# A change to a kernel

A Trainium2 kernel in raw Bass. Each change is traced through the code before it is run; then its result is given, and at the end why.

## The inputs

From the reference program:

~~~python
D_MODEL = 1024
BATCH = 1
SEQ = 512
DEPTH = 1
CHUNK = 64
N_META = 16
Q_BLOCK = 128
ROPE_THETA = 10000.0
EPS = 1e-6
NEG_INF = -1e30
BIG_ID = 2 ** 30
DIFF_HEADS = 4
DIFF_HEAD_DIM = 64
DIFF_V_DIM = 2 * DIFF_HEAD_DIM
DIFF_QK_WIDTH = DIFF_HEADS * 2 * DIFF_HEAD_DIM
DIFF_WIDTH = DIFF_HEADS * DIFF_V_DIM
FOX_HEADS = 8
FOX_HEAD_DIM = 64
FOX_WIDTH = FOX_HEADS * FOX_HEAD_DIM
DQ_OFF = 0
DK_OFF = DQ_OFF + DIFF_QK_WIDTH
DV_OFF = DK_OFF + DIFF_QK_WIDTH
FQ_OFF = DV_OFF + DIFF_WIDTH
FK_OFF = FQ_OFF + FOX_WIDTH
FV_OFF = FK_OFF + FOX_WIDTH
FF_OFF = FV_OFF + FOX_WIDTH
GA_OFF = FF_OFF + FOX_HEADS
GB_OFF = GA_OFF + D_MODEL
IN_COLS = GB_OFF + D_MODEL
PEER_HEADS = 8
PEER_N_KEYS = 128
PEER_N_EXPERTS = PEER_N_KEYS * PEER_N_KEYS
PEER_KEY_DIM = 256
PEER_HALF = PEER_KEY_DIM // 2
PEER_TOPK = 16
PEER_TOKEN_BLOCK = 256
kernel_name = "hybrid_diff_fox_peer_block"
_drawn_inputs = setup_inputs
def setup_inputs(seed: int = 0) -> dict:
    key = jax.random.key(seed)
    ks = jax.random.split(key, 20)
    f32 = jnp.float32
    nrm = lambda k, shape, s: jax.random.normal(k, shape, f32) * s
    gain = lambda k, shape: 1.0 + 0.05 * jax.random.normal(k, shape, f32)
    return {
        "x": jax.random.normal(ks[0], (BATCH, SEQ, D_MODEL), f32),
        "meta_tokens": nrm(ks[1], (N_META, D_MODEL), 1.0),
        "norm_mix_g": gain(ks[2], (DEPTH, D_MODEL)),
        "w_in": nrm(ks[3], (DEPTH, D_MODEL, IN_COLS), D_MODEL ** -0.5),
        "b_gate": nrm(ks[4], (DEPTH, 2 * D_MODEL), 0.02),
        "b_forget": 3.0 + nrm(ks[5], (DEPTH, FOX_HEADS), 0.1),
        "diff_qnorm_g": gain(ks[6], (DEPTH, DIFF_HEAD_DIM)),
        "diff_knorm_g": gain(ks[7], (DEPTH, DIFF_HEAD_DIM)),
        "diff_lambda": nrm(ks[8], (DEPTH, 4, DIFF_HEAD_DIM), 0.1),
        "diff_subln_g": gain(ks[9], (DEPTH, DIFF_V_DIM)),
        "fox_qnorm_g": gain(ks[10], (DEPTH, FOX_HEAD_DIM)),
        "fox_knorm_g": gain(ks[11], (DEPTH, FOX_HEAD_DIM)),
        "w_branch_diff": nrm(ks[12], (DEPTH, DIFF_WIDTH, D_MODEL), DIFF_WIDTH ** -0.5),
        "w_branch_fox": nrm(ks[13], (DEPTH, FOX_WIDTH, D_MODEL), FOX_WIDTH ** -0.5),
        "w_out": nrm(ks[14], (DEPTH, D_MODEL, D_MODEL), D_MODEL ** -0.5),
        "norm_ffn_g": gain(ks[15], (DEPTH, D_MODEL)),
        "peer_w_q": nrm(ks[16], (DEPTH, D_MODEL, PEER_HEADS * PEER_KEY_DIM), D_MODEL ** -0.5),
        "peer_subkeys": nrm(ks[17], (DEPTH, PEER_HEADS, 2, PEER_N_KEYS, PEER_HALF), PEER_HALF ** -0.5),
        "peer_u": nrm(ks[18], (DEPTH, PEER_N_EXPERTS, D_MODEL), D_MODEL ** -0.5),
        "peer_v": nrm(ks[19], (DEPTH, PEER_N_EXPERTS, D_MODEL), 0.5),
    }
def setup_inputs(seed=0):
    import zlib
    import numpy as np
    out = dict(_drawn_inputs(seed))
    spreads = {}
    factors = {'b_gate': 3.981, 'fox_qnorm_g': 2.925, 'fox_knorm_g': 2.909}
    for name, (base, spread) in spreads.items():
        noise = np.random.default_rng([zlib.crc32(name.encode()), seed]).standard_normal(out[name].shape)
        drawn = base * np.exp(spread * noise) if base else spread * noise
        out[name] = __import__('jax').numpy.asarray(drawn.astype(out[name].dtype))
    for name, factor in factors.items():
        out[name] = (out[name] * factor).astype(out[name].dtype)
    return out
~~~

## The kernel

This version passes the check below. Parts that the changes do not touch are left out, as marked.

~~~python
from contextlib import ExitStack
import concourse.bass as bass
from concourse import mybir
ALU = mybir.AluOpType
ACT = mybir.ActivationFunctionType
AX = mybir.AxisListType
F32 = mybir.dt.float32
BF16 = mybir.dt.bfloat16
U32 = mybir.dt.uint32
P = 128
D = 1024
KD = D // P
SEQ = 512
N_META = 16
NT = SEQ // P
KEYS = SEQ + N_META
# ... lines 17 to 20 left out
DH, DV, DPAIRS = 64, 128, 4
N_DIFF, N_FOX = 4, 8
W = 512
DQ, DK, DVO, FQ, FK, FV = (i * W for i in range(6))
# ... lines 25 to 61 stand in the diff
        ident_bf = sb("ident_bf", [P, P], BF16)
        mask_bf = sb("mask_bf", [P, 2, P], BF16)
        small = sb("small", [P, K_W])
# ... lines 65 to 73 left out
        ss = sb("ss", [P, 8])
        std = sb("std", [P, 8])
        rstd = sb("rstd", [P, 8])
# ... lines 77 to 91 stand in the diff
        qraw = work[:, 1536:2048]
        qA = work[:, 2048:2560]
# ... lines 94 to 97 left out
        tg = work[:, 0:2048].rearrange("p (n w) -> p n w", n=4)
        merged = work[:, 2048:3072]
# ... lines 100 to 106 stand in the diff
        cand = work[:, 2816:3072]
        hot = work[:, 3072:3584].rearrange("p (h k a) -> p h k a", h=2, k=TOPK)
        decL = [work[0:16, 0:W].rearrange("p (h q) -> p h q", h=4),
                work[0:16, 5632:5632 + W].rearrange("p (h q) -> p h q", h=4)]
        def routing(at, dt, *dims):
            n = 1
            for d in dims:
                n *= d
            v = work[:, at:at + n] if dt is F32 else work[:, at:at + n].bitcast(dt)
            names = "abc"[:len(dims)]
            return v.rearrange(f"p ({' '.join(names)}) -> p {' '.join(names)}", **dict(zip(names, dims)))
        top = routing(5120, F32, 2 * PH, TOPK)
        topi = routing(5376, U32, 2 * PH, TOPK)
        topf = routing(5632, F32, 2 * PH, TOPK)
        best = routing(5888, F32, PH, TOPK)
# ... lines 122 to 139 stand in the diff
        act_step = sem("act_step")
        setup = sem("setup")
        iota_ready = sem("iota_ready")
# ... lines 143 to 145 left out
        xn_ready = sem("xn_ready")
# ... lines 147 to 181 left out
        h2_ready = sem("h2_ready")
        h2T_psum = sem("h2T_psum")
        h2T_ready = sem("h2T_ready")
        pq_copied = sem("pq_copied")
        pqT_psum = sem("pqT_psum")
        pqT_copied = sem("pqT_copied")
        key_scores = sem("key_scores")
        keys_taken = sem("keys_taken")
# ... lines 190 to 203 stand in the diff
        tiles = [(s * P, P) for s in range(NT)] + [(SEQ, N_META)]
        NKT = len(tiles)
# ... lines 206 to 211 left out
        cost = {"kv": 20, "kT": 4, "forget": 8, "q": 8, "qT": 3, "unit": 5, "heads_out": 5, "gate": 7, "yT": 2,
                "branch": 4, "merge": 5, "out": 7, "h2": 4, "h2T": 3, "pq": 7, "keys": 9, "route": 8}
# ... lines 214 to 237 stand in the diff
            first_chunk[key] = len(all_chunks)
            all_chunks.extend(v[:, k:k + WK, c0:c0 + W] for k in range(0, k_tiles, WK))
# ... lines 240 to 252 left out
        def group_done(k_tiles, *key):
            return first_chunk[key] + k_tiles // WK
# ... lines 255 to 266 left out
        def wait_kv(eng, p, g, i):
            if i < len(PASSES[p]) - 1:
                before = 0 if p == 0 else 4 * (len(PASSES[0]) - 1)
# ... lines 270 to 286 stand in the diff
        def _(sp):
# ... lines 288 to 294 stand in the diff
                sp.dma_start(wring[:, n % WSLOTS, :, :], all_chunks[n]).then_inc(w_in_sem[n % WSLOTS], 16)
            load_x(0, token_order[0])
            load_x(1, token_order[1])
# ... lines 298 to 304 stand in the diff
            consts += [(bgate[32 * n:32 * n + 1, :], b_gate[:, n * W:(n + 1) * W]) for n in range(4)]
            assert len(consts) == N_LOADS
            for dst, src in consts:
                sp.dma_start(dst, src).then_inc(consts_in, 16)
            for n in range(WSLOTS):
                load_chunk(n)
# ... lines 311 to 331 stand in the diff
            idm = ident[:, 0:P]
            tri = ident[:, P:2 * P]
            def use_chunks(key, k_tiles, lhs, acc, bias=None):
                if bias is not None:
                    nc.tensor.matmul(acc, *bias, start=True, stop=False)
                for j in range(k_tiles // WK):
                    n = first_chunk[key] + j
                    pe.wait_ge(w_in_sem[n % WSLOTS], 16 * (n // WSLOTS + 1))
                    for i in range(WK):
                        k = j * WK + i
                        mm = nc.tensor.matmul(acc, lhs(k), wring[:, n % WSLOTS, i, :],
                                              start=(k == 0 and bias is None), stop=(k == k_tiles - 1))
                    mm.then_inc(chunk_done, 1)
            def turn(dst, src, r=P):
                for j in range(src.shape[-1] // P):
                    mm = nc.tensor.transpose(dst[:, j * P:j * P + r], src[0:r, j * P:(j + 1) * P], ident[0:r, 0:r])
                return mm
            def headsT(key, r):
# ... lines 350 to 353 left out
                turn(TR, heads[i % 2], r).then_inc(headsT_ready, 1)
# ... lines 355 to 489 left out
            def yT_(t, b):
# ... lines 491 to 495 left out
                turn(TR, (ya, yb)[b]).then_inc(yT_psum, 1)
# ... lines 497 to 501 left out
            def merge(t, _):
                pe.wait_ge(merged_ready, 2 * t + 2)
                turn(SC, merged).then_inc(mT_psum, 1)
            def out_(t, n):
                pe.wait_ge(mT_ready, t + 1)
# ... lines 507 to 518 stand in the diff
                turn(TR, pq[:, n % 2, :]).then_inc(pqT_psum, 1)
                pe.wait_ge(pqT_copied, m + 1)
                if m >= 1:
                    pe.wait_ge(keys_taken, m)
                for j in range(4):
# ... lines 524 to 542 stand in the diff
                pe.wait_ge(xn_ready, i + 1)
                if i >= 2:
                    pe.wait_ge(hT_ready, i - 1)
                turn(SC[:, (i % 2) * D:(i % 2 + 1) * D], xn[i % 2], r).then_inc(xT_ready, 1)
            pe.wait_ge(hT_ready, NKT)
# ... lines 548 to 557 stand in the diff
            def after(ins):
                steps[0] += 1
                ins.then_inc(act_step, 1)
                act.wait_ge(act_step, steps[0])
            def squares(dst, src, acc=None):
                nc.scalar.activation(dst, src, ACT.Square, accum_out=acc).then_inc(sq_ready, 1)
            def root(r, n):
                roots[0] += 1
                act.wait_ge(var_ready, roots[0])
                nc.scalar.activation(std[0:r, 0:n], ss[0:r, 0:n], ACT.Sqrt).then_inc(std_ready, 1)
            def copy(dst, src, signal):
                nc.scalar.activation(dst, src, ACT.Copy).then_inc(signal, 1)
# ... lines 570 to 631 left out
            def gate_(t, n):
                act.wait_ge(ya_ready, t + 1)
                act.wait_ge(chunk_done, group_done(KD, "gate", t, n))
                nc.scalar.activation(tg[:, n, :], bank(n), ACT.Tanh, scale=0.5).then_inc(tanh_ready, 1)
            def merge(t, _):
                act.wait_ge(mT_psum, t + 1)
# ... lines 638 to 648 stand in the diff
            def keys(t, n):
# ... lines 650 to 653 left out
                copy(pqT.rearrange("p j q -> p (j q)"), TR[:, :], pqT_copied)
# ... lines 655 to 677 stand in the diff
                r = tiles[s][1]
# ... lines 679 to 692 stand in the diff
            def after(ins):
                steps[0] += 1
                ins.then_inc(dve_step, 1)
                dve.wait_ge(dve_step, steps[0])
# ... lines 697 to 699 left out
            def inverse_root(r, n, width, scale=None):
                nc.vector.tensor_scalar(ss[0:r, 0:n], ss[0:r, 0:n], 1.0 / width, EPS, ALU.mult,
                                        ALU.add).then_inc(var_ready, 1)
# ... lines 703 to 707 left out
            def norm_heads(key, r, psum, which, tile, scale):
# ... lines 709 to 723 left out
                H = DH // 2
# ... lines 725 to 825 left out
            def heads_out(t, _):
                after(nc.vector.reciprocal(rsum[:, 8:16], psum_p[:, 8:16]))
                dve.wait_ge(pv_done, 12 * (t + 1))
                nc.vector.tensor_tensor(v3(yb), v3(OV[:, :]), rsum[:, 8:16].unsqueeze(2).to_broadcast([P, 8, DH]),
                                        ALU.mult).then_inc(yb_ready, 1)
# ... lines 831 to 834 left out
                nc.vector.tensor_tensor(y3, y3, rstd[:, 0:4].unsqueeze(2).to_broadcast([P, 4, DV]),
                                        ALU.mult).then_inc(ya_ready, 1)
            def yT_(t, b):
                dve.wait_ge(yT_psum, 2 * t + b + 1)
                dst = yT[:, b, :, :].rearrange("p k q -> p (k q)")
                if b == 0:
                    nc.vector.tensor_scalar(dst, TR[:, :], small[:, K_SUB:K_SUB + 1], 1.0 - LAMBDA_INIT,
                                            ALU.mult, ALU.mult).then_inc(yT_ready, 1)
                else:
                    nc.vector.tensor_copy(dst, TR[:, :]).then_inc(yT_ready, 1)
            def merge(t, _):
                for n in range(2):
                    dve.wait_ge(chunk_done, group_done(4, "branch", t, 2 + n))
# ... lines 848 to 851 left out
                    nc.vector.tensor_tensor(merged[:, n * W:(n + 1) * W], tg[:, n, :], tg[:, 2 + n, :],
# ... lines 853 to 868 stand in the diff
                ins = nc.vector.match_replace(scrap[:, 0:n], vals[:, 0:8], src, LOWEST)
                if signal is not None:
                    ins.then_inc(signal, 1)
# ... lines 872 to 876 left out
            def keys(t, n):
# ... lines 878 to 882 left out
            def route(t, n):
                m = 4 * t + n
                hh = slice(2 * n, 2 * n + 2)
                for h in (2 * n, 2 * n + 1):
                    after(nc.vector.tensor_tensor(cand.rearrange("p (a b) -> p a b", a=TOPK),
                                                  top[:, 2 * h, :].unsqueeze(2).to_broadcast([P, TOPK, TOPK]),
                                                  top[:, 2 * h + 1, :].unsqueeze(1).to_broadcast([P, TOPK, TOPK]),
# ... lines 890 to 896 stand in the diff
                nc.vector.tensor_scalar(posa[:, 0, :, :], posn[:, hh, :], 4, None, ALU.logical_shift_right)
# ... lines 898 to 904 stand in the diff
                                                      posf[:, c, h, :].unsqueeze(2).to_broadcast([P, TOPK, TOPK]),
# ... lines 906 to 908 left out
                    for h in range(2):
                        ins = nc.vector.tensor_tensor(hot[:, h, :, :], hot[:, h, :, :],
# ... lines 911 to 967 stand in the diff
                def gb(lo, hi):
# ... lines 969 to 972 left out
            for i in range(2):
                nc.vector.tensor_tensor_reduce(out=work[:, 5120:5120 + DH], in0=lam[:, 2 * i * DH:(2 * i + 1) * DH],
                                               in1=lam[:, (2 * i + 1) * DH:(2 * i + 2) * DH], scale=1.0, scalar=0.0,
                                               op0=ALU.mult, op1=ALU.add,
                                               accum_out=lamt[:, i:i + 1]).then_inc(lam_dots, 1)
# ... lines 978 to 980 left out
            nc.vector.tensor_scalar(lamt[:, 5:6], lamt[:, 4:5], -LAMBDA_INIT, None, ALU.add).then_inc(setup, 1)
            dve.wait_ge(setup, 1)
            def put_hT(i):
                c0, r = tiles[token_order[i]]
                dve.wait_ge(xT_ready, i + 1)
                src = SC[:, (i % 2) * D:(i % 2 + 1) * D].rearrange("p (k q) -> p k q", k=KD)[:, :, 0:r]
                nc.vector.tensor_tensor(hT[:, :, c0:c0 + r], src,
                                        small[:, K_MIXG:K_MIXG + KD].unsqueeze(2).to_broadcast([P, KD, r]),
                                        ALU.mult).then_inc(hT_ready, 1)
            for i, s in enumerate(token_order):
                r = tiles[s][1]
                wait_squares()
# ... lines 993 to 1026 stand in the diff
    from concourse.bass_utils import run_bass_kernel_spmd
    nc = bacc.Bacc("TRN2", target_bir_lowering=False, num_devices=1)
    def flat(name):
        return np.ascontiguousarray(np.asarray(inputs[name])[0])
# ... lines 1031 to 1035 left out
    table = np.concatenate([np.eye(P), tri, mask_d, mask_f], axis=1).astype(np.float32)
# ... lines 1037 to 1040 left out
    rope = np.concatenate([cos, cos, -sin, sin], axis=1).astype(np.float32)
    rope = np.ascontiguousarray(rope.reshape(NT + 1, P, 2 * DH).transpose(1, 0, 2))
    r = np.arange(P)
    lower = ((r >= 8) & (r < 16)).astype(np.float32)
    head = np.arange(N_FOX)[None, :]
    lsel = (r[:, None] == head).astype(np.float32)
# ... lines 1047 to 1055 stand in the diff
        "meta": np.ascontiguousarray(inputs["meta_tokens"]),
        "w_in": flat("w_in"), "b_gate": np.ascontiguousarray(inputs["b_gate"]),
        "b_forget": np.ascontiguousarray(inputs["b_forget"]),
# ... lines 1059 to 1069 stand in the diff
    return res.results[0]["out"].reshape(1, SEQ, D)
~~~

## The check

Each version is built for the chip and then run in the instruction-level simulator with its race detector on. The run must end, and the outputs must be finite and agree with the reference within bounds. A version can fail by a data race, a semaphore race, a deadlock, NaN or inf, wrong values, a read of memory that it has not written, or a refusal by the build. The simulator fills memory that was never written with NaN and refuses most reads of bytes that still belong to an earlier tile.

## Change 1, to the kernel above

~~~diff
--- before.py
+++ after.py
@@ -25,37 +25,54 @@
 FF = 6 * W
 GATES = FF + N_FOX
 PH, NKEYS, TOPK = 8, 128, 16
-NE = PH * TOPK
-RING = 8
+SLOTS = PH * TOPK
 WSLOTS = 4
 WK = 2
-NDIAG = 4
-V_ON_DVE = (1, 2, 3)
-N_PE = NE * (4 - len(V_ON_DVE)) // 4
-N_DVE = NE - N_PE
+GT = 32
+GBLK = SEQ // GT
+G4 = 4
+EB = 8
+NB = NKEYS // EB
+USLOTS = 4
 LOWEST = -3.0e38
 MASKED = -1.0e30
 C_ID, C_TRI, C_MASKD, C_MASKF, C_W = 0, P, 2 * P, 3 * P, 4 * P
-K_MIXG, K_FQG, K_FKG, K_SUB, K_ROW0, K_ROW1, K_LSEL, K_LNEG = 0, 8, 9, 10, 11, 12, 13, 21
-K_W = 29
-R_FFNG, R_QG, R_KG, R_LAM, R_W = 0, D, D + 64, D + 128, D + 128 + 256
-def build(nc, x, meta, w_in, b_gate, b_forget, w_bd, w_bf, w_out, w_pq, subkeys_t, experts,
-          table, cols, rows, rope, out):
+K_MIXG, K_FQG, K_FKG, K_SUB, K_ROW0, K_ROW1, K_LSEL, K_LNEG, K_FFNG = 0, 8, 9, 10, 11, 12, 13, 21, 29
+K_W = 37
+R_QG, R_KG, R_LAM, R_W = 0, DH, 2 * DH, 6 * DH
+def build(nc, x, meta, w_in, b_gate, b_forget, w_bd, w_bf, w_out, w_pq, subkeys_t, u_t, v,
+          table, cols, rows, rope, gate_map, out):
     with ExitStack() as ctx:
         def sb(name, shape, dt=F32):
             return ctx.enter_context(nc.sbuf_tensor(name, shape, dt))
         def sem(name):
             return ctx.enter_context(nc.semaphore(name))
-        ring = sb("ring", [P, RING, 2 * D])
-        hT = sb("hT", [P, KD, KEYS])
-        kT = sb("kT", [P, 2, DPAIRS, KEYS])
-        V = sb("V", [P, 2, NT + 1, W])
-        wring = sb("wring", [P, WSLOTS, WK, W])
-        hs = sb("hs", [P, 2, D])
-        h2 = sb("h2", [P, 2, D])
-        work = sb("work", [P, 6144])
-        subk = sb("subk", [P, 2 * PH, NKEYS])
-        ffng = sb("ffng", [P, D])
+        arena = sb("arena", [P, 36864])
+        spans = {}
+        def carve(names, at=0):
+            for name, n in names:
+                spans[name] = arena[:, at:at + n]
+                at += n
+            assert at <= 36864
+            return at
+        carve((("kT", 2 * DPAIRS * KEYS), ("V", 2 * (NT + 1) * W), ("hT", KD * KEYS), ("wring", WSLOTS * WK * W),
+               ("subk", 2 * PH * NKEYS), ("work", 6144), ("gbuf", 2 * NKEYS * GT), ("onehot", 2 * G4 * 2 * P)))
+        carve((("u", USLOTS * D), ("v0", EB * D), ("v1", EB * D), ("g0", EB * SEQ), ("g1", EB * SEQ),
+               ("w0", EB * SEQ), ("w1", EB * SEQ)))
+        kT = spans["kT"].rearrange("p (b j k) -> p b j k", b=2, j=DPAIRS)
+        V = spans["V"].rearrange("p (b s w) -> p b s w", b=2, s=NT + 1)
+        hT = spans["hT"].rearrange("p (k q) -> p k q", k=KD)
+        wring = spans["wring"].rearrange("p (s k w) -> p s k w", s=WSLOTS, k=WK)
+        subk = spans["subk"].rearrange("p (n k) -> p n k", n=2 * PH)
+        work = spans["work"]
+        gbuf = spans["gbuf"].rearrange("p (b e t) -> p b e t", b=2, e=NKEYS)
+        onehot = spans["onehot"].rearrange("p (b x c k) -> p b x c k", b=2, x=G4, c=2)
+        u_ring = spans["u"].rearrange("p (s k e) -> p s k e", s=USLOTS, k=KD)
+        v_buf = [spans[f"v{i}"].rearrange("p (j n) -> p j n", j=EB) for i in range(2)]
+        g_buf = [spans[f"g{i}"].rearrange("p (b j t) -> p b j t", b=GBLK, j=EB) for i in range(2)]
+        w_buf = [spans[f"w{i}"].rearrange("p (j q) -> p j q", j=EB) for i in range(2)]
+        hs = sb("hs", [P, NT, D])
+        h2T = sb("h2T", [P, KD, SEQ])
         ropeC = sb("ropeC", [P, 2, NT + 1, DH])
         ropeS = sb("ropeS", [P, 2, NT + 1, DH])
         ident = sb("ident", [P, 2 * P])
@@ -77,15 +94,15 @@
         nmax = sb("nmax", [P, 16])
         psum_p = sb("psum_p", [P, 16])
         rsum = sb("rsum", [P, 16])
+        sel = sb("sel", [P, 2, SLOTS])
+        gate = sb("gate", [P, SLOTS])
+        slot = sb("slot", [P, 3, P])
         iota16 = sb("iota16", [P, TOPK])
+        iota128 = sb("iota128", [P, NKEYS])
         gsum = sb("gsum", [P, 2, PH])
-        idx = sb("idx", [P, 2, NE], U32)
-        gate = sb("gate", [P, 2, NE])
-        dots = sb("dots", [P, 2 * RING])
-        acts = sb("acts", [P, 2 * RING])
-        wexp = sb("wexp", [P, 2 * RING])
-        diag = sb("diag", [P, NDIAG, P])
         xn = [work[:, 0:D], work[:, D:2 * D]]
+        xin = [gbuf[:, i, :, :].rearrange("p e t -> p (e t)")[:, 0:D] for i in range(2)]
+        xsq = gbuf[:, 0, :, :].rearrange("p e t -> p (e t)")[:, D:2 * D]
         heads = [work[:, 0:W], work[:, 5120:5120 + W]]
         qT = [work[:, 512:1024].rearrange("p (j q) -> p j q", j=DPAIRS),
               work[:, 1024:1536].rearrange("p (j q) -> p j q", j=DPAIRS)]
@@ -100,7 +117,7 @@
         mT = work[:, 3072:4096].rearrange("p (k q) -> p k q", k=KD)
         yT = work[:, 4096:5120].rearrange("p (b k q) -> p b k q", b=2, k=4)
         hsq = work[:, 5120:6144]
-        h2T = work[:, 0:1024].rearrange("p (k q) -> p k q", k=KD)
+        h2 = work[:, 0:1024]
         pq = work[:, 1024:2048].rearrange("p (b w) -> p b w", b=2)
         pqT = work[:, 2048:2560].rearrange("p (j q) -> p j q", j=4)
         scrap = work[:, 2560:2816]
@@ -122,18 +139,20 @@
         posn = routing(6016, U32, PH, TOPK)
         posa = routing(3584, U32, 2, 2, TOPK)
         posf = routing(3648, F32, 2, 2, TOPK)
-        sel = routing(3712, F32, 2, 2, TOPK)
         SC = ctx.enter_context(nc.psum_tensor("SC", [P, 4 * W], F32))
         TR = ctx.enter_context(nc.psum_tensor("TR", [P, W], F32))
         OV = ctx.enter_context(nc.psum_tensor("OV", [P, W], F32))
         Y = ctx.enter_context(nc.psum_tensor("Y", [P, D], F32))
         def bank(i):
             return SC[:, i * W:(i + 1) * W]
+        def part_bank(o):
+            return (TR[:, :], OV[:, :], Y[:, 0:W], Y[:, W:2 * W])[o % 4]
         def meta_T(c):
             b = (c % 2) * 2 * W
             return SC[0:N_META, b + 640:b + 640 + P]
         consts_in = sem("consts_in")
         x_in = [sem("x_in0"), sem("x_in1")]
+        res_in = sem("res_in")
         w_in_sem = [sem(f"w_landed{i}") for i in range(WSLOTS)]
         chunk_done = sem("chunk_done")
         dve_step = sem("dve_step")
@@ -190,14 +209,20 @@
         gate_shift = sem("gate_shift")
         gate_exp = sem("gate_exp")
         route_ready = sem("route_ready")
-        row_landed = [sem(f"row_landed{i}") for i in range(RING)]
-        dot_ready = sem("dot_ready")
+        slot_psum = sem("slot_psum")
+        slot_ready = sem("slot_ready")
+        onehot_ready = sem("onehot_ready")
+        gmap_psum = sem("gmap_psum")
+        gmap_copied = sem("gmap_copied")
+        gmap_stored = sem("gmap_stored")
+        u_landed = [sem(f"u_landed{i}") for i in range(USLOTS)]
+        v_landed = [sem(f"v_landed{i}") for i in range(2)]
+        g_landed = [sem(f"g_landed{i}") for i in range(2)]
+        pre_ready = sem("pre_ready")
         act_ready = sem("act_ready")
         wexp_ready = sem("wexp_ready")
-        diag_ready = sem("diag_ready")
-        row_used = sem("row_used")
-        row_used_dve = sem("row_used_dve")
-        out_ready = sem("out_ready")
+        part_ready = sem("part_ready")
+        part_added = sem("part_added")
         out_stored = sem("out_stored")
         N_CONST = 10
         KV = [DK, FK, DVO, FV]
@@ -214,24 +239,25 @@
         def kv_pieces(p):
             return [("kv", (p, 0)), ("kT", (p, 0)), ("kv", (p, 1)), ("kT", (p, 1)), ("kv", (p, 2)), ("kv", (p, 3)),
                     ("forget", p)]
-        def experts_and_front(t):
+        def gates_and_front(t):
             pieces = []
             if t + 1 < NT:
                 pieces = (kv_pieces(1) if t == 0 else []) + front
-            total, done, e, order = sum(cost[k] for k, _ in pieces), 0, 0, []
+            groups = P // G4
+            total, done, e, order = sum(cost[k] for k, _ in pieces), 0, 0, [("slots", t, 0)]
             for k, a in pieces:
                 done += cost[k]
                 order.append((k, t + 1, a))
-                e1 = min(NE, 2 * (NE * done // total // 2))
+                e1 = groups * done // total
                 if e1 > e:
-                    order.append(("experts", t, (e, e1)))
+                    order.append(("gmap", t, (e, e1)))
                     e = e1
-            if e < NE:
-                order.append(("experts", t, (e, NE)))
-            return order + [("finish", t, 0)]
+            if e < groups:
+                order.append(("gmap", t, (e, groups)))
+            return order
         order = [(k, 0, a) for k, a in kv_pieces(0) + front]
         for t in range(NT):
-            order += experts_and_front(t)
+            order += gates_and_front(t)
         all_chunks, first_chunk = [], {}
         def add_group(key, w, c0, k_tiles):
             v = w.rearrange("(k p) n -> p k n", p=P)
@@ -270,17 +296,9 @@
                 eng.wait_ge(kv_ready, before + g * (len(PASSES[p]) - 1) + i + 1)
             else:
                 eng.wait_ge(chunk_done, group_done(KD, "kv", (p, g)))
-        def pe_count(n):
-            return n // 4 * (4 - len(V_ON_DVE)) + len([j for j in range(n % 4) if j not in V_ON_DVE])
-        def dve_count(n):
-            return n - pe_count(n)
-        N_LOADS = 14
+        N_LOADS = 13
         CONSTS = 16 * N_LOADS
-        def hsb(t):
-            return (NKT + 1 + t) % 2
-        def x_count(t):
-            i = NKT + 1 + t
-            return 16 * len([j for j in [*range(NKT), *range(NKT + 1, i + 1)] if j % 2 == i % 2])
+        N_GROUPS = SEQ // G4
         token_order = [NT, 0, 1, 2, 3]
         block = ctx.enter_context(nc.Block())
         @block.sync
@@ -288,7 +306,7 @@
             def load_x(i, t):
                 c0, r = tiles[t]
                 src = x[c0:c0 + r, :] if t < NT else meta
-                sp.dma_start(hs[0:r, i % 2, :], src).then_inc(x_in[i % 2], 16)
+                sp.dma_start(xin[i % 2][0:r, :], src).then_inc(x_in[i % 2], 16)
             def load_chunk(n):
                 if n >= WSLOTS:
                     sp.wait_ge(chunk_done, n - WSLOTS + 1)
@@ -298,7 +316,7 @@
             consts = [(small[:, :], cols), (ident[:, :], table[:, 0:2 * P]),
                       (work[:, 2048:2048 + 2 * P], table[:, 2 * P:C_W]),
                       (ropeC[:, 0, :, :], rope[:, :, 0:DH]), (ropeS[:, 0, :, :], rope[:, :, DH:2 * DH]),
-                      (work[:, 4096:4096 + R_W - D], rows[:, D:R_W]), (ffng[:, :], rows[:, 0:D]),
+                      (work[:, 4096:4096 + R_W], rows),
                       (subk[:, :, :], subkeys_t),
                       (wf[:, :, :], w_in[:, FF:FF + N_FOX].rearrange("(k p) n -> p k n", p=P)),
                       (bf[:, :], b_forget)]
@@ -311,21 +329,37 @@
             for i in range(2, NKT):
                 sp.wait_ge(xn_ready, i - 1)
                 load_x(i, token_order[i])
-            sp.wait_ge(xn_ready, NKT)
-            load_x(NKT + 1, 0)
-            n = WSLOTS
             for t in range(NT):
-                while n < group_done(KD, "pq", t, 3):
-                    load_chunk(n)
-                    n += 1
-                if t >= 1:
-                    sp.wait_ge(out_ready, t)
-                    sp.dma_start(out[(t - 1) * P:t * P, :], hs[:, hsb(t - 1), :]).then_inc(out_stored, 16)
-                    sp.wait_ge(out_stored, 16 * t)
-                if t + 1 < NT:
-                    load_x(NKT + 2 + t, t + 1)
-            sp.wait_ge(out_ready, NT)
-            sp.dma_start(out[(NT - 1) * P:NT * P, :], hs[:, hsb(NT - 1), :]).then_inc(out_stored, 16)
+                sp.dma_start(hs[:, t, :], x[t * P:(t + 1) * P, :]).then_inc(res_in, 16)
+            for n in range(WSLOTS, len(all_chunks)):
+                load_chunk(n)
+            def load_u(n):
+                if n >= USLOTS:
+                    sp.wait_ge(pre_ready, n - USLOTS + 1)
+                sp.dma_start(u_ring[:, n % USLOTS, :, :], u_t[n]).then_inc(u_landed[n % USLOTS], 16)
+            def load_v(b):
+                if b >= 2:
+                    sp.wait_ge(part_ready, EB * (b - 1))
+                for j in range(0, EB, EB // 2):
+                    e0 = (EB * b + j) * P
+                    sp.dma_start(v_buf[b % 2][:, j:j + EB // 2, :],
+                                 v[e0:e0 + EB // 2 * P, :].rearrange("(j p) n -> p j n", p=P)
+                                 ).then_inc(v_landed[b % 2], 16)
+            def load_g(b):
+                if b >= 2:
+                    sp.wait_ge(wexp_ready, EB * (b - 1))
+                sp.dma_start(g_buf[b % 2].rearrange("p b j t -> p b (j t)"),
+                             gate_map[:, :, b * EB:(b + 1) * EB, :].rearrange("b p e t -> p b (e t)")
+                             ).then_inc(g_landed[b % 2], 16)
+            sp.wait_ge(gmap_stored, 16 * GBLK)
+            for b in range(NB):
+                load_g(b)
+                for n in range(EB * b, EB * (b + 1)):
+                    load_u(n)
+                load_v(b)
+            for t in range(NT):
+                sp.wait_ge(part_added, EB * (NB - 1) + 2 * t + 2)
+                sp.dma_start(out[t * P:(t + 1) * P, :], hs[:, t, :]).then_inc(out_stored, 16)
             sp.wait_ge(out_stored, 16 * NT)
         @block.tensor
         def _(pe):
@@ -507,12 +541,12 @@
                 use_chunks(("out", t, n), KD, lambda k: mT[:, k, :], bank(2 + n))
             def h2T_(t, _):
                 pe.wait_ge(h2_ready, t + 1)
-                turn(SC, h2[:, hsb(t), :]).then_inc(h2T_psum, 1)
+                turn(SC, h2).then_inc(h2T_psum, 1)
             def pq_(t, n):
                 pe.wait_ge(h2T_ready, t + 1)
                 if n >= 2:
                     pe.wait_ge(pq_copied, 4 * t + n - 1)
-                use_chunks(("pq", t, n), KD, lambda k: h2T[:, k, :], bank(2 + n % 2))
+                use_chunks(("pq", t, n), KD, lambda k: h2T[:, k, t * P:(t + 1) * P], bank(2 + n % 2))
             def keys(t, n):
                 m = 4 * t + n
                 pe.wait_ge(pq_copied, m + 1)
@@ -524,19 +558,45 @@
                     mm = nc.tensor.matmul(OV[:, j * P:(j + 1) * P], pqT[:, j, :], subk[:, 4 * n + j, :],
                                           start=True, stop=True)
                 mm.then_inc(key_scores, 1)
-            def experts_(t, span):
-                for e in range(*span):
-                    if e % 4 in V_ON_DVE:
-                        continue
-                    if e == 0 and t >= 1:
-                        pe.wait_ge(out_ready, t)
-                    n = N_PE * t + pe_count(e)
-                    pe.wait_ge(diag_ready, n + 1)
-                    for i in range(2):
-                        mm = nc.tensor.matmul(Y[:, i * W:(i + 1) * W], diag[:, n % NDIAG, :],
-                                              ring[:, e % RING, D + i * W:D + (i + 1) * W],
-                                              start=(e == 0), stop=(pe_count(e) == N_PE - 1))
-                    mm.then_inc(row_used, 1)
+            def slots(t, _):
+                pe.wait_ge(route_ready, 4 * t + 4)
+                pe.wait_ge(pqT_copied, 4 * t + 4)
+                for c, src in enumerate((sel[:, 0, :], sel[:, 1, :], gate[:, :])):
+                    mm = nc.tensor.transpose(TR[:, c * P:(c + 1) * P], src, idm)
+                mm.then_inc(slot_psum, 1)
+            def gmap(t, span):
+                for m in range(*span):
+                    n = t * (P // G4) + m
+                    pe.wait_ge(onehot_ready, n + 1)
+                    if n >= 2:
+                        pe.wait_ge(gmap_copied, n - 1)
+                    for i in range(G4):
+                        y0 = (n % 2) * W + i * P
+                        mm = nc.tensor.matmul(Y[:, y0:y0 + P], onehot[:, n % 2, i, 1, :], onehot[:, n % 2, i, 0, :],
+                                              start=True, stop=True)
+                    mm.then_inc(gmap_psum, 1)
+            def dense_u(b):
+                for j in range(EB):
+                    n = EB * b + j
+                    pe.wait_ge(u_landed[n % USLOTS], 16 * (n // USLOTS + 1))
+                    if n >= 4:
+                        pe.wait_ge(act_ready, n - 3)
+                    for k in range(KD):
+                        mm = nc.tensor.matmul(bank(n % 4), u_ring[:, n % USLOTS, k, :], h2T[:, k, :],
+                                              start=(k == 0), stop=(k == KD - 1))
+                    mm.then_inc(pre_ready, 1)
+            def dense_v(b):
+                pe.wait_ge(wexp_ready, EB * (b + 1))
+                pe.wait_ge(v_landed[b % 2], 32 * (b // 2 + 1))
+                for o in range(2 * NT):
+                    n = 2 * NT * b + o
+                    if n >= 4:
+                        pe.wait_ge(part_added, n - 3)
+                    for j in range(EB):
+                        mm = nc.tensor.matmul(part_bank(o), w_buf[b % 2][:, j, o // 2 * P:(o // 2 + 1) * P],
+                                              v_buf[b % 2][:, j, o % 2 * W:(o % 2 + 1) * W],
+                                              start=(j == 0), stop=(j == EB - 1))
+                    mm.then_inc(part_ready, 1)
             pe.wait_ge(consts_in, CONSTS)
             for i, s in enumerate(token_order):
                 r = tiles[s][1]
@@ -548,10 +608,16 @@
             pe.wait_ge(setup, 1)
             work_of = {"kv": kv, "kT": kT_, "forget": forget, "q": q, "qT": qT_, "unit": unit, "heads_out": heads_out,
                        "gate": gate_, "yT": yT_, "branch": branch, "merge": merge, "out": out_, "h2T": h2T_,
-                       "pq": pq_, "keys": keys, "experts": experts_}
+                       "pq": pq_, "keys": keys, "slots": slots, "gmap": gmap}
             for k, t, a in order:
                 if k in work_of:
                     work_of[k](t, a)
+            pe.wait_ge(gmap_copied, N_GROUPS)
+            for b in range(NB + 1):
+                if b < NB:
+                    dense_u(b)
+                if b >= 1:
+                    dense_v(b - 1)
         @block.scalar
         def _(act):
             steps, roots = [0], [0]
@@ -638,11 +704,8 @@
                 copy(mT.rearrange("p k q -> p (k q)"), SC[:, 0:D], mT_ready)
             def h2_(t, _):
                 act.wait_ge(hs_ready, 2 * t + 2)
-                squares(hsq, hs[:, hsb(t), :], ss[:, 0:1])
+                squares(hsq, hs[:, t, :], ss[:, 0:1])
                 root(P, 1)
-            def h2T_(t, _):
-                act.wait_ge(h2T_psum, t + 1)
-                copy(h2T.rearrange("p k q -> p (k q)"), SC[:, 0:D], h2T_ready)
             def pq_(t, n):
                 act.wait_ge(chunk_done, group_done(KD, "pq", t, n))
                 copy(pq[:, n % 2, :], bank(2 + n % 2), pq_copied)
@@ -655,23 +718,17 @@
             def route(t, n):
                 m = 4 * t + n
                 act.wait_ge(gate_shift, m + 1)
-                g_ = gate[:, t % 2, n * 2 * TOPK:(n + 1) * 2 * TOPK]
+                g_ = gate[:, n * 2 * TOPK:(n + 1) * 2 * TOPK]
                 nc.scalar.activation(g_, g_, ACT.Exp).then_inc(gate_exp, 1)
-            def experts_(t, span):
-                for e in range(*span, 2):
-                    act.wait_ge(dot_ready, NE * t + e + 2)
-                    w = e % (2 * RING)
-                    nc.scalar.activation(acts[:, w:w + 2], dots[:, w:w + 2], ACT.Gelu).then_inc(act_ready, 1)
-                    act.wait_ge(wexp_ready, (NE * t + e) // 2 + 1)
-                    for j in (e, e + 1):
-                        if j % 4 in V_ON_DVE:
-                            continue
-                        n = N_PE * t + pe_count(j)
-                        if n >= NDIAG:
-                            act.wait_ge(row_used, n - NDIAG + 1)
-                        w = j % (2 * RING)
-                        nc.scalar.activation(diag[:, n % NDIAG, :], ident[:, 0:P], ACT.Copy,
-                                             scale=wexp[:, w:w + 1]).then_inc(diag_ready, 1)
+            def gmap(t, span):
+                for m in range(*span):
+                    n = t * (P // G4) + m
+                    blk, i = divmod(n, GT // G4)
+                    act.wait_ge(gmap_psum, n + 1)
+                    if i == 0 and blk >= 2:
+                        act.wait_ge(gmap_stored, 16 * (blk - 1))
+                    copy(gbuf[:, blk % 2, :, i * G4:(i + 1) * G4].rearrange("p e t -> p t e"),
+                         Y[:, (n % 2) * W:(n % 2 + 1) * W].rearrange("p (t e) -> p t e", t=G4), gmap_copied)
             act.wait_ge(lam_dots, 2)
             nc.scalar.activation(lamt[:, 2:4], lamt[:, 0:2], ACT.Exp).then_inc(lam_exp, 1)
             for i, s in enumerate(token_order):
@@ -679,14 +736,20 @@
                 act.wait_ge(x_in[i % 2], 16 * (i // 2 + 1))
                 if i >= 1:
                     act.wait_ge(xn_ready, i)
-                squares(ring[0:r, i, 0:D], hs[0:r, i % 2, :], ss[0:r, 0:1])
+                squares(xsq[0:r, :], xin[i % 2][0:r, :], ss[0:r, 0:1])
                 root(r, 1)
             work_of = {"kv": kv, "kT": kT_, "forget": forget, "q": q, "unit": unit, "heads_out": heads_out, "gate": gate_,
-                       "merge": merge, "h2": h2_, "h2T": h2T_, "pq": pq_, "keys": keys, "route": route,
-                       "experts": experts_}
+                       "merge": merge, "h2": h2_, "pq": pq_, "keys": keys, "route": route,
+                       "gmap": gmap}
             for k, t, a in order:
                 if k in work_of:
                     work_of[k](t, a)
+            for n in range(NKEYS):
+                b, j = divmod(n, EB)
+                act.wait_ge(pre_ready, n + 1)
+                if b >= 2:
+                    act.wait_ge(part_ready, EB * (b - 1))
+                nc.scalar.activation(w_buf[b % 2][:, j, :], bank(n % 4), ACT.Gelu).then_inc(act_ready, 1)
         @block.vector
         def _(dve):
             steps, sums = [0], [0]
@@ -853,16 +916,20 @@
                                             ALU.add).then_inc(merged_ready, 1)
             def out_(t, n):
                 dve.wait_ge(chunk_done, group_done(KD, "out", t, n))
-                if n == 0:
-                    dve.wait_ge(x_in[hsb(t)], x_count(t))
-                hb = hs[:, hsb(t), n * W:(n + 1) * W]
+                if n == 0 and t == 0:
+                    dve.wait_ge(res_in, 16 * NT)
+                hb = hs[:, t, n * W:(n + 1) * W]
                 nc.vector.scalar_tensor_tensor(out=hb, in0=bank(2 + n), scalar=0.5, in1=hb, op0=ALU.mult,
                                                op1=ALU.add).then_inc(hs_ready, 1)
             def h2_(t, _):
                 wait_squares()
                 inverse_root(P, 1, D)
-                nc.vector.scalar_tensor_tensor(out=h2[:, hsb(t), :], in0=hs[:, hsb(t), :], scalar=rstd[:, 0:1],
-                                               in1=ffng[:, :], op0=ALU.mult, op1=ALU.mult).then_inc(h2_ready, 1)
+                nc.vector.tensor_scalar(h2, hs[:, t, :], rstd[:, 0:1], None, ALU.mult).then_inc(h2_ready, 1)
+            def h2T_(t, _):
+                dve.wait_ge(h2T_psum, t + 1)
+                nc.vector.tensor_tensor(h2T[:, :, t * P:(t + 1) * P], SC[:, 0:D].rearrange("p (k q) -> p k q", k=KD),
+                                        small[:, K_FFNG:K_FFNG + KD].unsqueeze(2).to_broadcast([P, KD, P]),
+                                        ALU.mult).then_inc(h2T_ready, 1)
             def top16(vals, inds, src, n, signal=None, value=None):
                 after(nc.vector.max(vals[:, 0:8], src))
                 nc.vector.max_index(inds[:, 0:8], vals[:, 0:8], src)
@@ -890,7 +957,9 @@
                                                   ALU.add))
                     top16(best[:, h, :], posn[:, h, :], cand, TOPK * TOPK)
                 e0 = n * 2 * TOPK
-                g2 = gate[:, t % 2, e0:e0 + 2 * TOPK].rearrange("p (h k) -> p h k", h=2)
+                if t >= 1 and n == 0:
+                    dve.wait_ge(slot_psum, t)
+                g2 = gate[:, e0:e0 + 2 * TOPK].rearrange("p (h k) -> p h k", h=2)
                 nc.vector.tensor_tensor(g2, best[:, hh, :], best[:, hh, 0:1].to_broadcast([P, 2, TOPK]),
                                         ALU.subtract).then_inc(gate_shift, 1)
                 nc.vector.tensor_copy(topf[:, 4 * n:4 * n + 4, :], topi[:, 4 * n:4 * n + 4, :])
@@ -898,7 +967,7 @@
                 after(nc.vector.tensor_scalar(posa[:, 1, :, :], posn[:, hh, :], TOPK - 1, None, ALU.bitwise_and))
                 after(nc.vector.tensor_copy(work[:, 3648:3712], work[:, 3584:3648].bitcast(U32)))
                 if m == 0:
-                    dve.wait_ge(iota_ready, 1)
+                    dve.wait_ge(iota_ready, 2)
                 for c in range(2):
                     for h in range(2):
                         ins = nc.vector.tensor_tensor(hot[:, h, :, :],
@@ -911,57 +980,52 @@
                                                       topf[:, 4 * n + 2 * h + c, :].unsqueeze(1)
                                                       .to_broadcast([P, TOPK, TOPK]), ALU.mult)
                     after(ins)
-                    after(nc.vector.tensor_reduce(sel[:, c, :, :].rearrange("p h k -> p (h k)"),
+                    after(nc.vector.tensor_reduce(sel[:, c, e0:e0 + 2 * TOPK],
                                                   hot.rearrange("p h k a -> p (h k) a"), AX.X, ALU.add))
                 dve.wait_ge(gate_exp, m + 1)
                 after(nc.vector.tensor_reduce(gsum[:, 0, hh], g2, AX.X, ALU.add))
                 after(nc.vector.reciprocal(gsum[:, 1, hh], gsum[:, 0, hh]))
-                nc.vector.tensor_tensor(g2, g2, gsum[:, 1, hh].unsqueeze(2).to_broadcast([P, 2, TOPK]), ALU.mult)
-                nc.vector.scalar_tensor_tensor(out=idx[:, t % 2, e0:e0 + 2 * TOPK],
-                                               in0=sel[:, 0, :, :].rearrange("p h k -> p (h k)"),
-                                               scalar=float(NKEYS), in1=sel[:, 1, :, :].rearrange("p h k -> p (h k)"),
-                                               op0=ALU.mult, op1=ALU.add).then_inc(route_ready, 1)
-                dve.wait_ge(route_ready, m + 1)
-            def weigh(t, e):
-                n, w = NE * t + e, e % (2 * RING)
-                dve.wait_ge(act_ready, n // 2 + 1)
-                nc.vector.tensor_tensor(wexp[:, w:w + 2], acts[:, w:w + 2], gate[:, t % 2, e:e + 2],
-                                        ALU.mult).then_inc(wexp_ready, 1)
-                for j in (e, e + 1):
-                    if j % 4 not in V_ON_DVE:
-                        continue
-                    dve.wait_ge(wexp_ready, n // 2 + 1)
-                    k = N_DVE * t + dve_count(j)
-                    if k >= 1:
-                        dve.wait_ge(row_used_dve, k)
-                    hb = hs[:, hsb(t), :]
-                    w = j % (2 * RING)
-                    nc.vector.scalar_tensor_tensor(out=hb, in0=ring[:, j % RING, D:2 * D], scalar=wexp[:, w:w + 1],
-                                                   in1=hb, op0=ALU.mult, op1=ALU.add).then_inc(row_used_dve, 1)
-            def experts_(t, span):
-                for e in range(*span):
-                    n = NE * t + e
-                    dve.wait_ge(row_landed[e % RING], 16 * (n // RING + 1))
-                    u_row = ring[:, e % RING, 0:D]
-                    w = e % (2 * RING)
-                    nc.vector.tensor_tensor_reduce(out=u_row, in0=u_row, in1=h2[:, hsb(t), :], scale=1.0, scalar=0.0,
-                                                   op0=ALU.mult, op1=ALU.add,
-                                                   accum_out=dots[:, w:w + 1]).then_inc(dot_ready, 1)
-                    if e % 2 == 1 and e > span[0] + 1:
-                        weigh(t, e - 3)
-                weigh(t, span[1] - 2)
-            def finish(t, _):
-                dve.wait_ge(row_used, N_PE * (t + 1))
-                dve.wait_ge(row_used_dve, N_DVE * (t + 1))
-                hb = hs[:, hsb(t), :]
-                nc.vector.tensor_tensor(hb, hb, Y[:, :], ALU.add).then_inc(out_ready, 1)
+                nc.vector.tensor_tensor(g2, g2, gsum[:, 1, hh].unsqueeze(2).to_broadcast([P, 2, TOPK]),
+                                        ALU.mult).then_inc(route_ready, 1)
+            def slots(t, _):
+                dve.wait_ge(slot_psum, t + 1)
+                nc.vector.tensor_copy(slot[:, :, :].rearrange("p c q -> p (c q)"), TR[:, 0:3 * P]).then_inc(slot_ready, 1)
+                dve.wait_ge(slot_ready, t + 1)
+            def gmap(t, span):
+                for m in range(*span):
+                    n = t * (P // G4) + m
+                    if n >= 2:
+                        dve.wait_ge(gmap_psum, n - 1)
+                    for i in range(G4):
+                        q_ = m * G4 + i
+                        nc.vector.tensor_scalar(onehot[:, n % 2, i, 0, :], iota128[:, :], slot[:, 0, q_:q_ + 1],
+                                                slot[:, 2, q_:q_ + 1], ALU.is_equal, ALU.mult)
+                        ins = nc.vector.tensor_scalar(onehot[:, n % 2, i, 1, :], iota128[:, :], slot[:, 1, q_:q_ + 1],
+                                                      None, ALU.is_equal)
+                    ins.then_inc(onehot_ready, 1)
+            def gate_block(b):
+                for j in range(EB):
+                    n = EB * b + j
+                    if j == 0:
+                        dve.wait_ge(g_landed[b % 2], 16 * (b // 2 + 1))
+                    dve.wait_ge(act_ready, n + 1)
+                    w3 = w_buf[b % 2][:, j, :].rearrange("p (b t) -> p b t", b=GBLK)
+                    nc.vector.tensor_tensor(w3, w3, g_buf[b % 2][:, :, j, :], ALU.mult).then_inc(wexp_ready, 1)
+            def add_block(b):
+                for o in range(2 * NT):
+                    n = 2 * NT * b + o
+                    dve.wait_ge(part_ready, n + 1)
+                    if n >= 2 * NT:
+                        dve.wait_ge(part_added, n - 2 * NT + 1)
+                    y = hs[:, o // 2, o % 2 * W:(o % 2 + 1) * W]
+                    nc.vector.tensor_tensor(y, y, part_bank(o), ALU.add).then_inc(part_added, 1)
             nc.vector.memset(ones[:, :], 1.0)
             nc.vector.memset(cum2[:, :, :], 0.0)
             after(nc.vector.memset(logf[:, :, :], 0.0))
             dve.wait_ge(consts_in, CONSTS)
             nc.vector.tensor_copy(mask_bf[:, :, :].rearrange("p b k -> p (b k)"), work[:, 2048:2048 + 2 * P])
             after(nc.vector.tensor_copy(ident_bf[:, :], ident[:, 0:P]))
-            rw = work[:, 4096:4096 + R_W - D]
+            rw = work[:, 4096:4096 + R_W]
             qg, kg, lam = rw[:, 0:DH], rw[:, DH:2 * DH], rw[:, 2 * DH:2 * DH + 4 * DH]
             H = DH // 2
             for which, g in ((1, kg), (0, qg)):
@@ -993,34 +1057,31 @@
                 inverse_root(r, 1, D)
                 if i >= 2:
                     dve.wait_ge(xT_ready, i - 1)
-                nc.vector.tensor_scalar(xn[i % 2][0:r, :], hs[0:r, i % 2, :], rstd[0:r, 0:1], None,
+                nc.vector.tensor_scalar(xn[i % 2][0:r, :], xin[i % 2][0:r, :], rstd[0:r, 0:1], None,
                                         ALU.mult).then_inc(xn_ready, 1)
                 if i >= 1:
                     put_hT(i - 1)
             put_hT(NKT - 1)
             work_of = {"kv": kv, "kT": kT_, "forget": forget, "q": q, "qT": qT_, "unit": unit, "heads_out": heads_out,
-                       "yT": yT_, "merge": merge, "out": out_, "h2": h2_, "keys": keys, "route": route,
-                       "experts": experts_, "finish": finish}
+                       "yT": yT_, "merge": merge, "out": out_, "h2": h2_, "h2T": h2T_, "keys": keys,
+                       "route": route, "slots": slots, "gmap": gmap}
             for k, t, a in order:
                 if k in work_of:
                     work_of[k](t, a)
+            for b in range(NB + 1):
+                if b < NB:
+                    gate_block(b)
+                if b >= 1:
+                    add_block(b - 1)
         @block.gpsimd
         def _(pool):
             nc.gpsimd.iota(iota16[:, :], pattern=[[1, TOPK]], base=0, channel_multiplier=0,
                            allow_small_or_imprecise_dtypes=True).then_inc(iota_ready, 1)
-            for t in range(NT):
-                for e in range(NE):
-                    if e % (2 * TOPK) == 0:
-                        pool.wait_ge(route_ready, 4 * t + e // (2 * TOPK) + 1)
-                    n = NE * t + e
-                    if n >= RING:
-                        if e % 4 in V_ON_DVE:
-                            pool.wait_ge(row_used_dve, dve_count(n - RING) + 1)
-                        else:
-                            pool.wait_ge(row_used, pe_count(n - RING) + 1)
-                    pool.indirect_dma_start(ring[:, e % RING, :], None, experts[:, :],
-                                            bass.IndirectOffsetOnAxis(ap=idx[:, t % 2, e:e + 1], axis=0)
-                                            ).then_inc(row_landed[e % RING], 16)
+            nc.gpsimd.iota(iota128[:, :], pattern=[[1, NKEYS]], base=0, channel_multiplier=0,
+                           allow_small_or_imprecise_dtypes=True).then_inc(iota_ready, 1)
+            for blk in range(GBLK):
+                pool.wait_ge(gmap_copied, (blk + 1) * (GT // G4))
+                pool.dma_start(gate_map[blk], gbuf[:, blk % 2, :, :]).then_inc(gmap_stored, 16)
 def kernel(**inputs):
     import numpy as np
     import concourse.bacc as bacc
@@ -1047,9 +1108,9 @@
     lneg = -(r[:, None] - 8 == head).astype(np.float32)
     two = lambda a: np.concatenate([a, a])[:, None]
     cols = np.concatenate([flat("norm_mix_g").reshape(KD, P).T, two(flat("fox_qnorm_g")), two(flat("fox_knorm_g")),
-                           flat("diff_subln_g")[:, None], lower[:, None], 1.0 - lower[:, None], lsel, lneg],
-                          axis=1).astype(np.float32)
-    rows = np.concatenate([flat("norm_ffn_g"), flat("diff_qnorm_g"), flat("diff_knorm_g"),
+                           flat("diff_subln_g")[:, None], lower[:, None], 1.0 - lower[:, None], lsel, lneg,
+                           flat("norm_ffn_g").reshape(KD, P).T], axis=1).astype(np.float32)
+    rows = np.concatenate([flat("diff_qnorm_g"), flat("diff_knorm_g"),
                            flat("diff_lambda").reshape(-1)])
     arrays = {
         "x": np.ascontiguousarray(np.asarray(inputs["x"])[0]),
@@ -1059,11 +1120,13 @@
         "w_bd": flat("w_branch_diff"), "w_bf": flat("w_branch_fox"), "w_out": flat("w_out"),
         "w_pq": flat("peer_w_q"),
         "subkeys_t": np.ascontiguousarray(flat("peer_subkeys").transpose(3, 0, 1, 2).reshape(P, 2 * PH, NKEYS)),
-        "experts": np.concatenate([flat("peer_u"), flat("peer_v")], axis=1),
+        "u_t": np.ascontiguousarray(flat("peer_u").reshape(NKEYS, NKEYS, KD, P).transpose(0, 3, 2, 1)),
+        "v": flat("peer_v"),
         "table": table, "cols": cols, "rows": np.tile(rows[None, :], (P, 1)), "rope": rope,
     }
     aps = {n: nc.dram_tensor(n, a.shape, mybir.dt.from_np(a.dtype), kind="ExternalInput").ap()
            for n, a in arrays.items()}
+    aps["gate_map"] = nc.dram_tensor("gate_map", (GBLK, P, NKEYS, GT), F32, kind="Internal").ap()
     out = nc.dram_tensor("out", (SEQ, D), F32, kind="ExternalOutput").ap()
     build(nc, **aps, out=out)
     res = run_bass_kernel_spmd(nc, [arrays], core_ids=[0])
~~~

### Trace

1. Hunks in order.
- Constants: `SLOTS`, `GT=32`, `GBLK=16`, `G4=4`, `EB=8`, `NB=16`, `USLOTS=4`; `K_W` is 37 and `R_W` is 384.
- SBUF: one `arena` carved twice; `hs` holds four tiles; `h2T` leaves `work`, and so does `sel`; `gate` is now single; new `slot`, `iota128`; `xin` and `xsq` lie in `gbuf`; `h2` lies in `work[:, 0:1024]`.
- PSUM and semaphores: `part_bank` reuses TR, OV and both Y banks; `res_in`, `slot_*`, `gmap_*`, `u_landed`, `v_landed`, `g_landed`, `pre_ready` and `part_*` are new.
- Order: expert pieces become `slots` and `gmap`.
- SP: residual loads, all chunks, then u, v and g loads and four output stores.
- PE: `slots`, `gmap`, `dense_u`, `dense_v`. ACT: `gmap` copies, Gelu into `w_buf`. DVE: `h2T_`, `slots`, `gmap`, `gate_block`, `add_block`.
- Pool: a second iota and sixteen stores to `gate_map`. Host: `u_t`, `v`, an Internal `gate_map`, a wider `cols`.

2. Arena. The first carve is kT 4224, V to 9344, hT to 13568, wring to 17664, subk to 19712, work to 25856, gbuf to 34048, onehot to 36096. The second is u to 4096, v0 to 12288, v1 to 20480, g0 to 24576, g1 to 28672, w0 to 32768, w1 to 36864. Both fit. The named large old buffers took more bytes than the arena, `hs`, `h2T` and the small additions together, so space does not grow.

3. Is any first-carve byte still in use when the second carve is written? SP runs `sp.wait_ge(gmap_stored, 16 * GBLK)`, which is 256, the sum of all sixteen stores. The last store follows `gmap_copied` 128, which follows `gmap_psum` 128 and `onehot_ready` 128. All earlier PE, ACT and DVE work stands before those. ACT's Gelu writes follow `pre_ready`, which follows `u_landed`. The overlay closes.

4. Constants. The load list has nine entries plus four gates, 13, matching `N_LOADS`. `cols` has 8+1+1+1+1+1+8+8+8 = 37 columns, with the FFN gain at 29. `rows` has 64+64+256 = 384. All agree.

5. Input side. `load_x(i)` for i=2 waits `xn_ready` 1, so `xin[0]` has been read by DVE and, before that, by ACT. `xsq` is columns 1024 to 2047 of gbuf slot 0, clear of `xin[0]`. `res_in` is waited at 64, the total of four loads, before the first residual add. These hold.

6. Does `h2` in `work[:, 0:1024]` collide with `tg`, `heads[0]` or `qT`? DVE writes it after `chunk_done` of the out projection, so earlier PE reads are over, and the last `tg` use is DVE's own merge. PE reads it after `h2_ready`. DVE's next tile follows its wait on `h2T_psum`. `h2T_` has one PSUM operand and one SBUF operand, legal for VectorE, and PE waits `h2T_ready`.

7. Slots. PE waits `route_ready` 4t+4 and `pqT_copied` 4t+4, then transposes three [128,128] pieces into TR. `gate` is now single; at t=1, n=0 DVE waits `slot_psum` 1 before rewriting it, and the `sel` writes follow. Can the next tile's heads overwrite TR before the slot copy? Heads are produced by DVE after its `slots` step; the wait in `headsT` is in left-out lines, but the transpose reads those heads. No printed conflict appears.

8. Gate map on PE and DVE. `onehot` n=2 waits `gmap_psum` 1, n=127 waits 126: group n-2 has been consumed. PE waits `gmap_copied` n-1, so the Y bank n%2 has been read. Four matmuls use disjoint 128-column parts, each complete by itself, so clearing the bits harms nothing. The output is [second key, first key]. `u_t[n]` is [P, KD, second key] for first key n, and `v` rows 128n+p agree. Token 32·blk+t agrees with `w3`. `iota128` is covered by `iota_ready` 2. The values agree.

9. gbuf reuse. ACT writes block blk into `gbuf[:, blk % 2]` after `act.wait_ge(gmap_stored, 16 * (blk - 1))`. Pool runs `pool.wait_ge(gmap_copied, (blk + 1) * (GT // G4))`, then `pool.dma_start(gate_map[blk], gbuf[:, blk % 2, :, :]).then_inc(gmap_stored, 16)`. Can two stores be outstanding at once?
 - Store 0 is issued at `gmap_copied` 8.
 - Copies n=8 to 15 fill slot 1 with no wait on `gmap_stored`, since blk=1 is below 2.
 - At `gmap_copied` 16 Pool issues store 1; nothing makes Pool wait for store 0.
 - At n=16 ACT waits `gmap_stored` ≥ 16, meaning store 0. Up to 32 increments may be coming, from both stores.

10. Does queue order settle which store meets that wait? The Trainium skill's DMA page says each transfer's 16 come from engines that finish independently, that two transfers through the same engine are not ordered in their completion, and that with two DMAs in flight on one semaphore a wait for the earlier count can be filled by the later one's increments. Its remedy is one semaphore per in-flight slot. With, for example, 12 increments from store 0 and 4 from store 1, ACT passes and writes slot 0 while store 0 still reads it.

11. Does another wait cover it? For n=16 ACT also waits `gmap_psum` 17, which depends on `onehot_ready` and `gmap_copied`; neither involves a store. The same holds at blk=3 (wait 32, stores 1 and 2) and at blk=15 (wait 224, stores 13 and 14). The overlap is not certain in time, but no edge excludes it. The total of 256 in step 3 stays sound. This is a wait that different increments can meet, with an SBUF race behind it.

12. Other shared counters. `u_landed` is per slot, and u load 4 waits `pre_ready` 1. `g_landed` is per buffer. `v_landed[b % 2]` takes two DMAs but is waited at 32, the pair; the next pair waits `part_ready` 8(b-1), after PE has consumed the earlier one. `out_stored` is waited at its total. Only `gmap_stored` has intermediate waits with two transfers in flight.

13. Dense loop. Bank n%4 is rewritten after `act_ready` n-3. `w_buf[0]` for b=2 waits `part_ready` 8, all of `dense_v(0)`. Part bank n=4 waits `part_added` 1. DVE reaches `add_block(0)` after `gate_block(1)`, which needs `dense_u(1)`; PE runs that before `dense_v(0)`. SP's `load_g(2)` waits `wexp_ready` 8, reached in `gate_block(0)`. In the last trip `dense_v(15)` waits `wexp_ready` 128 and `v_landed[1]` 256. Output tile 3 waits `part_added` 128. No cycle appears.

14. Weighing. Layout, values, legality and the dense pipeline close. The one open place is step 10: `gmap_stored` serves two gbuf slots, and its first ambiguous wait is at group 16. The wait itself is where the fault would be met, ahead of the overwritten bytes behind it, so a semaphore race is the forecast. The remaining chance of passing is that same-queue stores are treated as completing in order.

Verdict before the run: it fails with a semaphore race (chance of passing: 36 in 100).

### Result

The version failed with a semaphore race.

~~~text
SemaphoreRace: Activation (I-6960) waits for semaphore $168 gmap_stored >= 16, which can be met by Pool (I-12081) (incremented it to 16) and also by Pool (I-12083) (incremented it to 32): on hardware the wait may pass after either.
~~~

## Trying a fix

Steps 9 and 10 found this fault: the message's Activation wait for `gmap_stored >= 16` is block 2's, at group 16, and the two Pool increments, to 16 and 32, are stores 0 and 1. Each `gbuf` slot needs its own count.

~~~diff
--- before.py
+++ after.py
@@ -215,5 +215,5 @@
         gmap_psum = sem("gmap_psum")
         gmap_copied = sem("gmap_copied")
-        gmap_stored = sem("gmap_stored")
+        gmap_stored = [sem(f"gmap_stored{i}") for i in range(2)]
         u_landed = [sem(f"u_landed{i}") for i in range(USLOTS)]
         v_landed = [sem(f"v_landed{i}") for i in range(2)]
@@ -352,5 +352,6 @@
                              gate_map[:, :, b * EB:(b + 1) * EB, :].rearrange("b p e t -> p b (e t)")
                              ).then_inc(g_landed[b % 2], 16)
-            sp.wait_ge(gmap_stored, 16 * GBLK)
+            for i in range(2):
+                sp.wait_ge(gmap_stored[i], 16 * (GBLK // 2))
             for b in range(NB):
                 load_g(b)
@@ -727,5 +728,5 @@
                     act.wait_ge(gmap_psum, n + 1)
                     if i == 0 and blk >= 2:
-                        act.wait_ge(gmap_stored, 16 * (blk - 1))
+                        act.wait_ge(gmap_stored[blk % 2], 16 * (blk // 2))
                     copy(gbuf[:, blk % 2, :, i * G4:(i + 1) * G4].rearrange("p e t -> p t e"),
                          Y[:, (n % 2) * W:(n % 2 + 1) * W].rearrange("p (t e) -> p t e", t=G4), gmap_copied)
@@ -1082,5 +1083,5 @@
             for blk in range(GBLK):
                 pool.wait_ge(gmap_copied, (blk + 1) * (GT // G4))
-                pool.dma_start(gate_map[blk], gbuf[:, blk % 2, :, :]).then_inc(gmap_stored, 16)
+                pool.dma_start(gate_map[blk], gbuf[:, blk % 2, :, :]).then_inc(gmap_stored[blk % 2], 16)
 def kernel(**inputs):
     import numpy as np
~~~

Block 2 now waits for 16 on slot 0 and block 15 for 112 on slot 1. Store blk follows copies that waited for store blk-2, so each semaphore has one store in flight. SP waits for 128 on each, eight stores apiece, before the overlay. One semaphore is added, while the change dropped eight `row_landed`. The remaining risk is a second fault in the overlay, TR reuse or the dense loop, which the early stop may have hidden. Chance of passing: 80 in 100.

The patched version passed the check.

The run confirms that, with one count per `gbuf` slot, the race is gone and no second fault shows; the patched version was not run on a chip. The patch cures the fault. Copies of a block still wait for the store two blocks earlier, so no overlap and no part of the change is given up, at the price of one more semaphore. A count per slot is not the only cure, though: had Pool waited for store blk - 1 to land before issuing store blk, one semaphore would have served, but two stores could no longer be in flight together.

## Why change 1 failed

The Trainium skill's DMA page gives the rule in step 10: one semaphore per in-flight slot. Before the change there was no `gate_map` store, and the row loads kept the rule with one `row_landed` per ring slot.

By that page a chip could be harmed too: ACT could overwrite slot 0 while the store still reads it, leaving wrong gates in `gate_map` (not run).

The trace in hindsight. Steps 9 to 11 decided it, and they hold.

Step 12 is false in "Only `gmap_stored` has intermediate waits with two transfers in flight". `v_landed[b % 2]` also has them: the two half loads of one buffer fly together, and the wait of 32 for b=0 is intermediate, as the semaphore ends at 256. It is safe because it asks for the whole pair, and the next pair is ordered after that wait through `part_ready`; the step itself had said so.

Step 7 rested on left-out lines for `headsT`. The patched version keeps the arena's layout, the `slots` step and the dense loop unchanged, so the check accepts them; that settles nothing about the chip.

To carry over. When DMAs of several slots count on one semaphore, look at each wait for less than the total and ask whether a DMA that it does not count is ordered after the wait, or after the increments that it does count. If neither holds, give each slot its own semaphore or add one of those two orders.
